# A change to a kernel

A Trainium2 kernel in raw Bass. Each change is traced through the code before it is run; then its result is given, and at the end why.

## The inputs

From the reference program:

~~~python
D_MODEL = 2048
BATCH = 1
SEQ = 512
DEPTH = 1
GRID_W = 64
ROPE_THETA = 10000.0
RMS_EPS = 1e-6
Q_BLOCK = 128
N_HEADS_A = 8
N_KV_A = 2
HEAD_DIM_A = 128
GROUPS_A = N_HEADS_A // N_KV_A
N_HEADS_B = 8
Q_LORA = 512
KV_LORA = 512
NOPE_DIM_B = 128
ROPE_DIM_B = 64
V_DIM_B = 128
QK_DIM_B = NOPE_DIM_B + ROPE_DIM_B
D_FF = ((8 * D_MODEL // 3 + 255) // 256) * 256
PLE_DIM = 256
COL_SIZES = (
    N_HEADS_A * HEAD_DIM_A,
    N_KV_A * HEAD_DIM_A,
    N_KV_A * HEAD_DIM_A,
    Q_LORA,
    KV_LORA,
    ROPE_DIM_B,
    D_MODEL,
    D_MODEL,
)
IN_COLS = sum(COL_SIZES)
SPLITS = tuple(int(s) for s in np.cumsum(COL_SIZES)[:-1])
kernel_name = "hybrid_gqa_mla_gated_encoder_block"
_drawn_inputs = setup_inputs
def setup_inputs(seed: int = 0) -> dict:
    key = jax.random.key(seed)
    ks = jax.random.split(key, 32)
    f32 = jnp.float32
    def w(k, shape, fan_in):
        return jax.random.normal(k, shape, f32) * (fan_in ** -0.5)
    def gain(k, n):
        return 1.0 + 0.02 * jax.random.normal(k, (DEPTH, n), f32)
    return {
        "x": jax.random.normal(ks[0], (BATCH, SEQ, D_MODEL), f32),
        "p": jax.random.normal(ks[1], (DEPTH, BATCH, SEQ, PLE_DIM), f32),
        "g_mix": gain(ks[2], D_MODEL),
        "w_in": w(ks[3], (DEPTH, D_MODEL, IN_COLS), D_MODEL),
        "q_norm_a": gain(ks[4], HEAD_DIM_A),
        "k_norm_a": gain(ks[5], HEAD_DIM_A),
        "q_a_norm": gain(ks[6], Q_LORA),
        "w_q_b": w(ks[7], (DEPTH, Q_LORA, N_HEADS_B * QK_DIM_B), Q_LORA),
        "kv_a_norm": gain(ks[8], KV_LORA),
        "w_kv_b": w(ks[9], (DEPTH, KV_LORA, N_HEADS_B * (NOPE_DIM_B + V_DIM_B)), KV_LORA),
        "w_a_out": w(ks[10], (DEPTH, N_HEADS_A * HEAD_DIM_A, D_MODEL), N_HEADS_A * HEAD_DIM_A),
        "w_b_out": w(ks[11], (DEPTH, N_HEADS_B * V_DIM_B, D_MODEL), N_HEADS_B * V_DIM_B),
        "w_o": w(ks[12], (DEPTH, D_MODEL, D_MODEL), D_MODEL),
        "g_ffn": gain(ks[13], D_MODEL),
        "w_gate_up": w(ks[14], (DEPTH, D_MODEL, 2 * D_FF), D_MODEL),
        "w_down": w(ks[15], (DEPTH, D_FF, D_MODEL), D_FF),
        "g_ple": gain(ks[16], D_MODEL),
        "w_ple_gate": w(ks[17], (DEPTH, D_MODEL, D_MODEL), D_MODEL),
        "w_ple_proj": w(ks[18], (DEPTH, PLE_DIM, D_MODEL), PLE_DIM),
        "g_ple_post": gain(ks[19], D_MODEL),
        "g_final": 1.0 + 0.02 * jax.random.normal(ks[20], (D_MODEL,), f32),
    }
def setup_inputs(seed=0):
    import zlib
    import numpy as np
    out = dict(_drawn_inputs(seed))
    spreads = {}
    factors = {'g_mix': 8.0,
     'q_norm_a': 8.0,
     'k_norm_a': 8.0,
     'q_a_norm': 8.0,
     'kv_a_norm': 8.0,
     'g_ffn': 4.1,
     'g_ple': 64.0,
     'g_ple_post': 55.248,
     'g_final': 8.263}
    for name, (base, spread) in spreads.items():
        noise = np.random.default_rng([zlib.crc32(name.encode()), seed]).standard_normal(out[name].shape)
        drawn = base * np.exp(spread * noise) if base else spread * noise
        out[name] = __import__('jax').numpy.asarray(drawn.astype(out[name].dtype))
    for name, factor in factors.items():
        out[name] = (out[name] * factor).astype(out[name].dtype)
    return out
~~~

## The kernel

This version passes the check below. Parts that the changes do not touch are left out, as marked.

~~~python
from contextlib import ExitStack
import numpy as np
import concourse.bass as bass
from concourse import mybir
F32 = mybir.dt.float32
F32R = mybir.dt.float32r
ALU = mybir.AluOpType
ACT = mybir.ActivationFunctionType
AX_X = mybir.AxisListType.X
P = 128
SEQ = 512
D = 2048
KD = D // P
HEADS, KV_HEADS, HD = 8, 2, 128
GROUP = HEADS // KV_HEADS
LORA = 512
KL = LORA // P
ROPE_B = 64
QK_B = 128 + ROPE_B
D_FF = 5632
CHUNKS = D_FF // 512
PLE = 256
EPS = 1e-6
GRID_W = 64
THETA = 10000.0
COLS = 256
KP = 4
RAW = 4
HL = 2
C_Q, C_K, C_V = 0, 1024, 1280
C_CQ, C_CKV, C_KR = 1536, 2048, 2560
C_GA, C_GB = 2688, 4736
N_QKV, N_GATE = 0, 28
N_LAT = N_GATE + 8 * 8
N_B = N_LAT + 16
N_MERGE = N_B + 16
N_WO = N_MERGE + 32
N_FF = N_WO + 32
N_FF_LOOP = N_FF + 4
N_FF_LAST = N_FF_LOOP + 24 * (CHUNKS - 1)
N_E = N_FF_LAST + 12
N_D = N_E + 4
N_PLE = N_D + 8
N_END = N_PLE + 32
G_GATE = 7
G_LAT = G_GATE + 16
G_B = G_LAT + 4
G_MERGE = G_B + 16
G_WO = G_MERGE + 16
G_FF = G_WO + 8
G_FF_LOOP = G_FF + 1
G_FF_LAST = G_FF_LOOP + 12 * (CHUNKS - 1)
G_E = G_FF_LAST + 3
G_D = G_E + 8
G_PLE = G_D + 8
G_END = G_PLE + 8
G_MIX, G_FFN, G_PLEN, G_POST, G_FIN, G_QA, G_KVA, G_QN, G_KN = 0, 16, 32, 48, 64, 80, 84, 88, 89
GAINS = 90
OP_Q, OP_KR, OP_B = 4, 12, 13
def build(nc, xT, pT, gains, tables, mats, w_in, w_qb, w_kvb, w_a, w_b, w_o, w_gu, w_dn, w_pg, w_pp, outT):
    with ExitStack() as ctx:
        def sb(name, shape, dt=F32):
            return ctx.enter_context(nc.sbuf_tensor(name, shape, dt))
        def sem(name):
            return ctx.enter_context(nc.semaphore(name))
        raw = sb("raw", [P, RAW, KP, COLS])
        w_hi = sb("w_hi", [P, HL, KP, COLS], F32R)
        w_lo = sb("w_lo", [P, HL, KP, COLS], F32R)
        res = sb("res", [P, KD, SEQ])
        tmp = sb("tmp", [P, 4, SEQ])
        tab = sb("tab", [P, 4, SEQ])
        acc = sb("acc", [P, SEQ])
        rstd = sb("rstd", [P, 3, SEQ])
        cm = sb("cm", [P, 4, P])
        gn = sb("gn", [P, GAINS])
        eps = sb("eps", [P, 1])
        negmax = sb("negmax", [P, 4])
        psumrow = sb("psumrow", [P, 4])
        rrow = sb("rrow", [P, 4])
        r0 = sb("r0", [P, 8, 2, SEQ], F32R)
        r1 = sb("r1", [P, 8, 2, SEQ], F32R)
        r3 = sb("r3", [P, 8, 2, SEQ], F32R)
        with nc.sbuf_tensor("r2", [P, 8, 2, SEQ], F32R) as r2:
            pass
        emb = sb("emb", [P, KD, SEQ])
        ident, ones, swap_a, swap_b = (cm[:, i, :] for i in range(4))
        ps = ctx.enter_context(nc.psum_tensor("ps", [P, 8, SEQ], F32))
        gates = nc.dram_tensor("gates", [2, KD, P, SEQ], F32, kind="Internal").ap()
        raw_in = [sem(f"raw_in{i}") for i in range(RAW)]
        w_hi_done, w_lo_done, piece_used = sem("w_hi_done"), sem("w_lo_done"), sem("piece_used")
        emptied = sem("emptied")
        x_in = [sem(f"x_in{i}") for i in range(4)]
        x_first = sem("x_first")
        x_again = [sem(f"x_again{i}") for i in range(2)]
        gains_in, mats_in, tables_in, p_in = sem("gains_in"), sem("mats_in"), sem("tables_in"), sem("p_in")
        gate_in = [sem(f"gate_in{i}") for i in range(2)]
        gate_out = [sem(f"gate_out{i}") for i in range(2)]
        u_hi, u_lo = sem("u_hi"), sem("u_lo")
        sq_done, acc_done, tot_done = sem("sq_done"), sem("acc_done"), sem("tot_done")
        log_done, root_done, refine, rstd_done = sem("log_done"), sem("root_done"), sem("refine"), sem("rstd_done")
        hsq, htot, hlog, hroot = sem("hsq"), sem("htot"), sem("hlog"), sem("hroot")
        hrefine, hnorm = sem("hrefine"), sem("hnorm")
        swapped, by_cos, by_sin, roped = sem("swapped"), sem("by_cos"), sem("by_sin"), sem("roped")
        v_turned, op_hi, op_lo = sem("v_turned"), sem("op_hi"), sem("op_lo")
        scores, max_done, exp_done, rsum_done, p_done = (sem("scores"), sem("max_done"), sem("exp_done"),
                                                         sem("rsum_done"), sem("p_done"))
        p_turned, pt_hi, pt_lo, pv_done = sem("p_turned"), sem("pt_hi"), sem("pt_lo"), sem("pv_done")
        o_hi, o_lo = sem("o_hi"), sem("o_lo")
        gate_sig = sem("gate_sig")
        mrg_sum, mrg_hi, mrg_lo = sem("mrg_sum"), sem("mrg_hi"), sem("mrg_lo")
        ff_act, ff_mul, ff_hi, ff_lo = sem("ff_act"), sem("ff_mul"), sem("ff_hi"), sem("ff_lo")
        emb_group, emb_normed = sem("emb_group"), sem("emb_normed")
        tail_tile, tail_emptied, tail_mul, tail_res = (sem("tail_tile"), sem("tail_emptied"), sem("tail_mul"),
                                                       sem("tail_res"))
        pg_sig, pg_mul, pg_res, gained = sem("pg_sig"), sem("pg_mul"), sem("pg_res"), sem("gained")
        fin_dve, tail_sq, out_done = sem("fin_dve"), sem("tail_sq"), sem("out_done")
        set_done = sem("set_done")
        def u_tile(k):
            return (r0 if k < 8 else r1)[:, k % 8]
        def m_tile(k):
            return (r1 if k < 8 else r2)[:, k % 8]
        def as_2_by_512(slot):
            return slot.rearrange("p k c -> p (k c)").rearrange("p (k c) -> p k c", k=2)
        def sums(norm):
            return tab[:, 3, :] if norm == 4 else acc[:]
        def ff_pair(g):
            return (g - G_FF + 2) % 4
        def n_tile(k):
            return (r3 if k < 8 else r0)[:, k % 8]
        K_A, V_A, Q_A = [r2[:, 0], r2[:, 1]], [r2[:, 2], r2[:, 3]], r2[:, 4]
        PT_A = [r2[:, 5], r2[:, 6], r2[:, 7]]
        Q_B, PE_B, K_B, V_B, KR_B = (r1[:, i] for i in range(5))
        PT_B = [r1[:, 5], r1[:, 6], r1[:, 7]]
        PT_BANK = [4, 5, 7, 4]
        P_T = [r1[:, 4], r1[:, 5]]
        PROB = 8
        GATE_IN = [12, 8]
        LAST = N_PLE + 28
        LAST_HI, LAST_LO = r1[:, 0:4], r1[:, 4:8]
        TAIL_PAIR = [2 * ff_pair(G_PLE + 7), 2 * ff_pair(G_PLE + 8)]
        TAIL_SUM = [2 * ff_pair(G_PLE + 9), 2 * ff_pair(G_PLE + 10)]
        HALF = [slice(0, 256), slice(256, 512)]
        def as_4_by_256(slot):
            return slot.rearrange("p k c -> p (k c)").rearrange("p (k c) -> p k c", k=4)
        block = ctx.enter_context(nc.Block())
        @block.sync
        def _(sp):
            def load(n, j, w, k0, col, cols=COLS):
                src = w[k0 * P:(k0 + KP) * P, :].rearrange("(k p) c -> p k c", p=P)[:, :, bass.ds(col, cols)]
                if not isinstance(n, int) or n >= RAW:
                    sp.wait_ge(w_lo_done, n - RAW + 1)
                sp.dma_start(raw[:, j, :, 0:cols], src).then_inc(raw_in[j], 16)
            x_v = xT.rearrange("(k p) s -> p k s", p=P)
            load(0, 0, w_in, 0, C_K)
            sp.dma_start(res[:, 0:2, :], x_v[:, 0:2, :]).then_inc(x_first, 16)
            sp.dma_start(res[:, 2:4, :], x_v[:, 2:4, :]).then_inc(x_in[0], 16)
            load(1, 1, w_in, 4, C_K)
# ... lines 158 to 161 left out
            sp.dma_start(res[:, 12:16, :], x_v[:, 12:16, :]).then_inc(x_in[3], 16)
            sp.dma_start(cm[:], mats).then_inc(mats_in, 16)
            n = 4
            for col in [C_V, C_KR, C_Q, C_Q + 256, C_Q + 512, C_Q + 768]:
# ... lines 166 to 209 left out
            def group4(n, w, col):
                for j in range(4):
                    load(n + j, j, w, 4 * j, col)
            def down_rows(n, row):
                for d in range(8):
                    src = w_dn[bass.ds(row, 512), d * COLS:(d + 1) * COLS].rearrange("(k p) c -> p k c", p=P)
                    sp.wait_ge(w_lo_done, n + d - RAW + 1)
                    sp.dma_start(raw[:, d % 4], src).then_inc(raw_in[d % 4], 16)
# ... lines 218 to 245 left out
        def _(pe):
            mm = nc.tensor.matmul
            def product(out, hi, lo, x, start, stop):
                mm(out, hi, x[:, 0, :], start=start, stop=False)
                mm(out, hi, x[:, 1, :], start=False, stop=False)
                return mm(out, lo, x[:, 0, :], start=False, stop=stop)
            def piece(n, j, bank, xs, first, last, tiles=2, before=None):
                pe.wait_ge(w_lo_done, n + 1)
                s = j % HL
                for k, x in enumerate(xs):
                    if before:
                        before(k)
                    for t in range(tiles):
                        i = product(ps[:, bank + t, :], w_hi[:, s, k, P * t:P * t + P], w_lo[:, s, k, P * t:P * t + P],
                                    x, first and k == 0, last and k == len(xs) - 1)
                i.then_inc(piece_used, 1)
            def free(g, lag=2):
                if not isinstance(g, int) or g >= lag:
                    pe.wait_ge(emptied, g - lag + 1)
            def total(norm, bank):
                pe.wait_ge(acc_done, [16, 20, 24, 40, 56, 72][norm])
                mm(ps[:, bank, :], ones, sums(norm), start=True, stop=True).then_inc(tot_done, 1)
            def head_total(m):
                pe.wait_ge(hsq, m + 1)
                mm(ps[:, 7:8, :], ones, res[:, 13:14, :], start=True, stop=True).then_inc(htot, 1)
            def head_swap(m, tile):
                pe.wait_ge(hnorm, m + 1)
                mm(ps[:, 7:8, :], swap_a, tile, start=True, stop=True).then_inc(swapped, 1)
            def turn_v(tile, bank):
                for kt in range(4):
                    i = nc.tensor.transpose(ps[:, bank, kt * P:(kt + 1) * P], tile[:, kt * P:(kt + 1) * P], ident)
                i.then_inc(v_turned, 1)
            def score(n, q_ops, k_ops, need):
                def part(q, qo, ko, start, stop):
                    return product(ps[:, 4 + q, :], qo[:, 0, q * P:(q + 1) * P], qo[:, 1, q * P:(q + 1) * P],
                                   ko, start, stop)
                pe.wait_ge(op_lo, need)
                for q in (range(4) if len(q_ops) == 1 else (0, 1, 3, 2)):
                    if q == 2 and not (isinstance(n, int) and n == 0):
                        pe.wait_ge(o_lo, n)
                    i = part(q, q_ops[0], k_ops[0], True, len(q_ops) == 1)
                    if len(q_ops) == 1:
                        i.then_inc(scores, 1)
                if len(q_ops) == 2:
                    pe.wait_ge(op_lo, need + 1)
                    for q in range(4):
                        part(q, q_ops[1], k_ops[1], False, True).then_inc(scores, 1)
            def turn_p(n, kt):
                if kt == 0:
                    pe.wait_ge(p_done, n * 4 + 4)
                if kt == 3:
                    pe.wait_ge(pt_lo, n * 4 + 1)
                for q in range(4):
                    i = nc.tensor.transpose(ps[:, PT_BANK[kt], q * P:(q + 1) * P],
                                            res[:, PROB + q, kt * P:(kt + 1) * P], ident)
                i.then_inc(p_turned, 1)
            def weigh(n, kt, v, pt):
                pe.wait_ge(pt_lo, n * 4 + kt + 1)
                product(ps[:, 6, :], v[:, 0, kt * P:(kt + 1) * P], v[:, 1, kt * P:(kt + 1) * P], pt[kt % 3],
                        kt == 0, kt == 3).then_inc(pv_done, 1)
            def u_pieces(j):
                return [u_tile(4 * j + k) for k in range(4)]
            def in_group(g, after=None, tiles=2):
                free(g)
                for j in range(4):
                    def tile_ready(k, j=j):
                        pe.wait_ge(u_lo, 4 * j + k + 1)
                    piece(4 * g + j, j, 2 * (g % 2), u_pieces(j), j == 0, j == 3, tiles,
                          tile_ready if g == 0 else None)
                    for step in (after or {}).get(j, []):
                        step()
            in_group(0)
            def first_total():
                pe.wait_ge(mats_in, 16)
                total(0, 7)
            in_group(1, {1: [first_total]})
# ... lines 322 to 327 left out
            def next_total(m):
                pe.wait_ge(by_sin, m)
                head_total(m)
            in_group(5, {0: [lambda: next_total(1)], 2: [lambda: head_swap(1, k1)],
                         3: [lambda: turn_v(res[:, 11, :], 5)]})
            in_group(6, {0: [lambda: next_total(2)], 2: [lambda: head_swap(2, q0)]})
            def gqa_head(h, kv, more):
                b = h * 8 + N_GATE
                score(h, [Q_A], [K_A[kv]], h + 5)
                free(h * 2 + G_GATE)
                piece(b, 0, 2, u_pieces(0), True, False)
                piece(b + 1, 1, 2, u_pieces(1), False, False)
                if more:
                    pe.wait_ge(exp_done, h * 4 + 4)
                    head_total(h + 3)
                piece(b + 2, 2, 2, u_pieces(2), False, False)
                piece(b + 3, 3, 2, u_pieces(3), False, True)
                if more:
                    head_swap(h + 3, res[:, bass.ds(h + 1, 1), :])
                turn_p(h, 0)
                turn_p(h, 1)
                free(h * 2 + G_GATE + 1)
                piece(b + 4, 4, 0, u_pieces(0), True, False)
                weigh(h, 0, V_A[kv], PT_A)
                if more:
                    pe.wait_ge(by_sin, h + 4)
                turn_p(h, 2)
                turn_p(h, 3)
                piece(b + 5, 5, 0, u_pieces(1), False, False)
                weigh(h, 1, V_A[kv], PT_A)
                weigh(h, 2, V_A[kv], PT_A)
                weigh(h, 3, V_A[kv], PT_A)
                piece(b + 6, 6, 0, u_pieces(2), False, False)
                piece(b + 7, 7, 0, u_pieces(3), False, True)
            gqa_head(0, 0, True)
            with pe.Fori(1, GROUP) as h:
                gqa_head(h, 0, True)
            with pe.Fori(GROUP, HEADS - 1) as h:
                gqa_head(h, 1, True)
            gqa_head(HEADS - 1, 1, False)
            def pe_swap(m, src, bank):
                mm(ps[:, bank, :], swap_b, src, start=True, stop=True).then_inc(swapped, 1)
            for g in range(4):
                free(G_LAT + g)
# ... lines 372 to 377 left out
            def mla_q(h, odd):
                free(h * 2 + G_B)
                piece(h * 2 + N_B, 0, 2, [r2[:, k] for k in range(4)], True, True, tiles=1 if odd else 2)
            def mla_kv(h, before=None):
                free(h * 2 + G_B + 1)
                piece(h * 2 + N_B + 1, 1, 0, [r2[:, 4 + k] for k in range(4)], True, True, before=before)
            def mla_swap(pair):
                pe.wait_ge(emptied, pair * 4 + G_B + 1)
                pe_swap(pair + 11, res[:, 1, :], 2)
            def mla_turn_v(h):
                pe.wait_ge(emptied, h * 2 + G_B + 2)
                turn_v(res[:, 3, :], 0)
            pe.wait_ge(u_lo, 20)
            mla_q(0, False)
            def first_kv(k):
                pe.wait_ge(u_lo, 21 + k)
                if k == 2:
                    pe.wait_ge(by_sin, 11)
                    total(2, 7)
                    mla_swap(0)
# ... lines 398 to 400 left out
            def mla_head(h, odd, between):
                n = h + HEADS
                rows = slice(ROPE_B, P) if odd else slice(0, ROPE_B)
                score(n, [Q_B, PE_B[rows]], [K_B, KR_B[rows]], h * 4 + OP_B + 2)
                between()
                turn_p(n, 0)
                turn_p(n, 1)
                turn_p(n, 2)
# ... lines 409 to 411 left out
                def up():
                    pe.wait_ge(by_sin, pair + 12)
                    mla_q(h + 1, not odd)
                    pe.wait_ge(op_lo, h * 4 + OP_B + 4)
                    mla_kv(h + 1)
# ... lines 417 to 428 left out
            def merge_group(pair, b, outputs_ready=None):
                free(pair * 2 + G_MERGE + b)
                r = (r3, r0)[b]
                for j in range(2):
                    if outputs_ready:
                        outputs_ready(j)
                    piece(pair * 4 + N_MERGE + 2 * b + j, j, 2 * (1 - b), [r[:, 4 * j + k] for k in range(4)],
                          j == 0, j == 1)
            def first_a():
                pe.wait_ge(o_lo, HEADS)
                pe.wait_ge(by_sin, 15)
                merge_group(0, 0)
# ... lines 441 to 444 left out
            def outputs_ready(j):
                pe.wait_ge(o_lo, HEADS + 4 * j + 4)
# ... lines 447 to 464 left out
            def n_group(g, n, pair):
                free(g, 4)
                for j in range(4):
                    piece(n + j, j, 2 * pair, [n_tile(4 * j + k) for k in range(4)], j == 0, j == 3)
            def down(g, n, pair0, need):
                pe.wait_ge(ff_lo, need)
                for d in range(8):
                    free(g + d, 4)
                    piece(n + d, d, 2 * ((pair0 + d) % 4), [r1[:, k] for k in range(4)], True, True)
            pe.wait_ge(op_lo, OP_B + 4 * HEADS)
            for j in range(4):
# ... lines 476 to 483 left out
            def next_and_down(c):
                n_group(c * 12 + G_FF + 4, c * 24 + N_FF_LOOP + 12, 2)
                down(c * 12 + G_FF + 5, c * 24 + N_FF_LOOP + 16, 3, c * 2 + 2)
                n_group(c * 12 + G_FF + 13, c * 24 + N_FF_LOOP + 24, 3)
                n_group(c * 12 + G_FF + 14, c * 24 + N_FF_LOOP + 28, 0)
                n_group(c * 12 + G_FF + 15, c * 24 + N_FF_LOOP + 32, 1)
# ... lines 490 to 517 left out
            def last_tile(th, t, step=None):
                for j in range(4):
                    if step and j == 3:
                        step()
                    if th == 0 and t == 0:
                        pe.wait_ge(w_lo_done, LAST + j + 1)
                    hi, lo = as_4_by_256(LAST_HI[:, j]), as_4_by_256(LAST_LO[:, j])
                    for k in range(4):
                        i = product(ps[:, TAIL_PAIR[th] + t, HALF[th]], hi[:, k, P * t:P * t + P],
                                    lo[:, k, P * t:P * t + P], n_tile(4 * j + k)[:, :, HALF[th]],
                                    j == 0 and k == 0, j == 3 and k == 3)
                i.then_inc(tail_tile, 1)
            def half_total(th):
                pe.wait_ge(emptied, G_PLE + 6 + th)
                pe.wait_ge(acc_done, 86)
                out = ps[:, TAIL_SUM[th], HALF[th]]
                mm(out, ones, sums(6)[:, HALF[th]], start=True, stop=False)
                pe.wait_ge(tail_sq, 2 * th + 1)
                mm(out, ones, tab[:, 0, HALF[th]], start=False, stop=False)
                pe.wait_ge(tail_sq, 2 * th + 2)
                mm(out, ones, tab[:, 1, HALF[th]], start=False, stop=True).then_inc(tot_done, 1)
            free(G_PLE + 7, 4)
            last_tile(0, 0)
# ... lines 541 to 546 left out
        def _(act):
            def copy(out, in_, scale=1.0):
                return nc.scalar.activation(out, in_, ACT.Copy, scale=scale)
            def whi(n, j):
                count = (n - j) * 4 + 16
                act.wait_ge(raw_in[j], count)
                if isinstance(n, int) and n >= LAST:
                    act.wait_ge(piece_used, N_D + 8)
                    copy(as_4_by_256(LAST_HI[:, j]), raw[:, j]).then_inc(w_hi_done, 1)
                    return
                if not isinstance(n, int) or n >= HL:
                    act.wait_ge(piece_used, n - HL + 1)
                copy(w_hi[:, j % HL], raw[:, j]).then_inc(w_hi_done, 1)
            def square(s, tile, sq, need, count):
                act.wait_ge(need, count)
                if s >= 2:
                    act.wait_ge(acc_done, s - 1)
                nc.scalar.activation(sq[:, s % 2, :], tile, ACT.Square).then_inc(sq_done, 1)
            def root(turn, bank, dst, width, t=slice(0, SEQ)):
                act.wait_ge(tot_done, turn + 1)
                nc.scalar.activation(rstd[:, dst, t], ps[:, bank, t], ACT.Ln, scale=1.0 / width,
                                     bias=eps[:]).then_inc(log_done, 1)
                act.wait_ge(log_done, turn + 1)
                nc.scalar.activation(rstd[:, dst, t], rstd[:, dst, t], ACT.Exp, scale=-0.5).then_inc(root_done, 1)
            sq_a = tmp[:, 2:4, :]
            sq_b = tab[:, 0:2, :]
            def head_square(m, tile, need, count):
                act.wait_ge(need, count)
                nc.scalar.activation(res[:, 13:14, :], tile, ACT.Square).then_inc(hsq, 1)
            def head_root(m):
                act.wait_ge(htot, m + 1)
                if not isinstance(m, int) or m > 0:
                    act.wait_ge(roped, m)
                nc.scalar.activation(res[:, 14, :], ps[:, 7, :], ACT.Ln, scale=1.0 / HD,
                                     bias=eps[:]).then_inc(hlog, 1)
                act.wait_ge(hlog, m + 1)
                nc.scalar.activation(res[:, 14, :], res[:, 14, :], ACT.Exp, scale=-0.5).then_inc(hroot, 1)
            def op_split(out, in_, scale=1.0, ops=1):
                copy(out[:, 0, :], in_, scale).then_inc(op_hi, ops)
            SA, SB = float(HD) ** -0.5, float(QK_B) ** -0.5
            def exps(n):
                for q in range(4):
                    act.wait_ge(max_done, n * 4 + q + 1)
                    if q == 0 and not (isinstance(n, int) and n == 0):
                        act.wait_ge(p_turned, n * 4)
                    nc.scalar.activation(res[:, PROB + q, :], ps[:, 4 + q, :], ACT.Exp, bias=negmax[:, q:q + 1],
                                         accum_out=psumrow[:, q:q + 1]).then_inc(exp_done, 1)
            def pt_split(n, kt, pt):
                act.wait_ge(p_turned, n * 4 + kt + 1)
                if kt == 3:
                    act.wait_ge(pv_done, n * 4 + 1)
                elif kt == 0 and not (isinstance(n, int) and n == 0):
                    act.wait_ge(pv_done, n * 4)
                copy(pt[kt % 3][:, 0, :], ps[:, PT_BANK[kt], :]).then_inc(pt_hi, 1)
            def o_split(n, out):
                act.wait_ge(pv_done, n * 4 + 4)
                copy(out, ps[:, 6:7, :]).then_inc(o_hi, 1)
            def ln_exp_table():
                nc.scalar.preload_act_table_set("natural_log_exp_and_others")
            act.dma_start(gn[:], gains).then_inc(gains_in, 16)
            ln_exp_table()
            def x_square(k):
                square(k, res[:, k, :], sq_a, u_hi, k + 1)
            for j in range(4):
# ... lines 611 to 616 left out
                for k in range(4 * j, 4 * j + 4):
                    if k == 2:
                        act.wait_ge(x_in[0], 16)
                    copy(u_tile(k)[:, 0, :], res[:, k, :], gn[:, G_MIX + k:G_MIX + k + 1]).then_inc(u_hi, 1)
                if j:
                    x_square(2 * j - 2)
# ... lines 623 to 653 left out
            def gate_sigmoid(h, branch):
                t = tmp[:, 2 * branch:2 * branch + 2, :]
                act.wait_ge(emptied, h * 2 + G_GATE + branch + 1)
                nc.scalar.activation(t, t, ACT.Sigmoid).then_inc(gate_sig, 1)
                act.wait_ge(gate_sig, h * 2 + branch + 1)
                act.dma_start(gates[branch].rearrange("k p s -> p k s")[:, bass.ds(h * 2, 2), :],
                              t).then_inc(gate_out[branch], 16)
            def gqa_head(h, kv, more):
                b = h * 8 + N_GATE
                ln_exp_table()
                exps(h)
                if more:
                    head_square(h + 3, res[:, bass.ds(h + 1, 1), :], hnorm, h + 3)
                whi(b + 2, 2)
                whi(b + 3, 3)
                if more:
                    head_root(h + 3)
                whi(b + 4, 0)
                whi(b + 5, 1)
                pt_split(h, 0, PT_A)
                pt_split(h, 1, PT_A)
                if more:
                    act.wait_ge(roped, h + 4)
                    op_split(Q_A, res[:, 15, :], SA)
# ... lines 678 to 681 left out
                whi(b + 7, 3)
                o_split(h, r3[:, bass.ds(h, 1), 0, :])
                whi(b + 8, 0)
                whi(b + 9, 1)
                gate_sigmoid(h, 1)
            gqa_head(0, 0, True)
            with act.Fori(1, GROUP) as h:
                gqa_head(h, 0, True)
            with act.Fori(GROUP, HEADS - 1) as h:
                gqa_head(h, 1, True)
            gqa_head(HEADS - 1, 1, False)
            ln_exp_table()
            act.wait_ge(gate_out[1], 16 * HEADS)
            for g in range(4):
# ... lines 696 to 699 left out
                for t in range(2):
                    k = 2 * g + t
                    act.wait_ge(emptied, G_LAT + g + 1)
                    copy(r2[:, k, 0, :], tmp[:, t, :], gn[:, G_QA + k:G_QA + k + 1]).then_inc(u_hi, 1)
                    square(16 + k, tmp[:, t, :], sq_a, emptied, G_LAT + g + 1)
            act.wait_ge(roped, 11)
            op_split(KR_B, res[:, 6, :])
            def mla_q_split(h):
                act.wait_ge(emptied, h * 2 + G_B + 1)
                act.wait_ge(scores, h * 4 + 4 * HEADS)
                op_split(Q_B, res[:, 0, :], SB)
            def mla_k_split(h, odd):
                act.wait_ge(emptied, h * 2 + G_B + 2)
                op_split(K_B, res[:, 2, :], ops=2 if odd else 1)
            def mla_pe_split(pair):
                act.wait_ge(roped, pair + 12)
                op_split(PE_B, res[:, 6, :], SB)
            def mla_v_split(h):
                act.wait_ge(v_turned, h + 3)
                act.wait_ge(pv_done, h * 4 + 4 * HEADS)
                op_split(V_B, ps[:, 0, :])
# ... lines 721 to 748 left out
            def merge_a(pair):
                whi(pair * 4 + N_MERGE + 2, 2)
                whi(pair * 4 + N_MERGE + 3, 3)
            def merge_b(pair, out):
                whi(pair * 4 + N_MERGE + 4, 0)
                whi(pair * 4 + N_MERGE + 5, 1)
                act.wait_ge(mrg_sum, pair + 1)
                copy(out, tmp[:, 0:2, :]).then_inc(mrg_hi, 1)
            exps(15)
            whi(N_MERGE + 2, 2)
# ... lines 759 to 772 left out
            for g in range(8):
                for j in range(4):
                    whi(N_WO + 4 * g + 2 + j, (2 + j) % 4)
                for t in range(2):
                    k = 2 * g + t
                    act.wait_ge(emptied, G_WO + g + 1)
                    copy(n_tile(k)[:, 0, :], res[:, k, :], gn[:, G_FFN + k:G_FFN + k + 1]).then_inc(u_hi, 1)
                    square(24 + k, res[:, k, :], sq_b, emptied, G_WO + g + 1)
            def ff_gate(g):
                act.wait_ge(emptied, g + 1)
                nc.scalar.activation(tmp[:, 0:2, :], tmp[:, 0:2, :], ACT.Silu).then_inc(ff_act, 1)
            def ff_hidden(e, half, down_before):
                act.wait_ge(ff_mul, e + 1)
                act.wait_ge(piece_used, down_before)
                copy(r1[:, 2 * half:2 * half + 2, 0, :], tmp[:, 2:4, :]).then_inc(ff_hi, 1)
            def four(n):
                for j in range(4):
                    whi(n + 2 + j, (2 + j) % 4)
# ... lines 791 to 795 left out
            for k in range(2):
                copy(P_T[k][:, 0, :], tab[:, 2 + k, :]).then_inc(u_hi, 1)
            def chunk(c, last):
                b, g = c * 24 + N_FF_LOOP, c * 12 + G_FF
# ... lines 800 to 821 left out
            def three_squares(slot):
                for i in range(3 * slot, min(3 * slot + 3, 32)):
                    k, g = i % 16, (G_E if i < 16 else G_D) + i % 16 // 2
                    square(40 + i, emb[:, k, :] if i < 16 else res[:, k, :], sq_b, emptied, g + 1)
            with act.Fori(0, CHUNKS - 1) as c:
                chunk(c, False)
            chunk(CHUNKS - 1, True)
            ln_exp_table()
            for d in range(8):
                whi(N_D + d + 2, (2 + d) % 4)
                three_squares(3 + d)
                for t in range(2):
                    k = 2 * d + t
                    act.wait_ge(emptied, G_D + d + 1)
                    copy(n_tile(k)[:, 0, :], res[:, k, :], gn[:, G_PLEN + k:G_PLEN + k + 1]).then_inc(u_hi, 1)
            def after_gate(g):
                for k in (2 * g, 2 * g + 1):
                    square(72 + k, res[:, k, :], sq_b, pg_res, g + 1)
                for k in (2 * g, 2 * g + 1):
                    copy(emb[:, k, :], res[:, k, :], gn[:, G_FIN + k:G_FIN + k + 1]).then_inc(gained, 1)
            for g in range(8):
                b = N_PLE + 4 * g
# ... lines 844 to 858 left out
            def tail_sigmoid(th, t):
                act.wait_ge(tail_emptied, 2 * th + t + 1)
                x = tmp[:, t, HALF[th]]
                nc.scalar.activation(x, x, ACT.Sigmoid).then_inc(pg_sig, 1)
            def tail_square(th, t):
                act.wait_ge(tail_res, 2 * th + t + 1)
                act.wait_ge(acc_done, 86)
                nc.scalar.activation(tab[:, t, HALF[th]], res[:, 14 + t, HALF[th]], ACT.Square).then_inc(tail_sq, 1)
            for th in range(2):
# ... lines 868 to 872 left out
                for k in (14, 15):
                    copy(emb[:, k, HALF[th]], res[:, k, HALF[th]], gn[:, G_FIN + k:G_FIN + k + 1]).then_inc(gained, 1)
                root(6 + th, TAIL_SUM[th], 0, D, HALF[th])
                if th == 0:
                    nc.scalar.preload_act_table(ACT.Sigmoid)
        @block.vector
        def _(dve):
            tt = nc.vector.tensor_tensor
            sq_b = tab[:, 0:2, :]
            stt = nc.vector.scalar_tensor_tensor
            def wlo(n, j):
                dve.wait_ge(w_hi_done, n + 1)
                if isinstance(n, int) and n >= LAST:
                    dve.wait_ge(piece_used, N_D + 8)
                    tt(as_4_by_256(LAST_LO[:, j]), raw[:, j], as_4_by_256(LAST_HI[:, j]),
                       ALU.subtract).then_inc(w_lo_done, 1)
                    return
                tt(w_lo[:, j % HL], raw[:, j], w_hi[:, j % HL], ALU.subtract).then_inc(w_lo_done, 1)
            def four(n):
                for j in range(4):
                    wlo(n + 2 + j, (2 + j) % 4)
            def both(r):
                return rstd[:, r:r + 1, :].broadcast_to([P, 2, SEQ])
            def empty(out, bank, r, n):
                dve.wait_ge(piece_used, n + 1)
                tt(out, ps[:, bank:bank + 2, :], both(r), ALU.mult).then_inc(emptied, 1)
            def refined(r, w, total_of, width, log, root, turn, count, done):
                base = turn * (4 if done is count else 3)
                dve.wait_ge(log, turn + 1)
                nc.vector.tensor_scalar(w, total_of, 1.0 / width, EPS, ALU.mult, ALU.add).then_inc(count, 1)
                dve.wait_ge(root, turn + 1)
                dve.wait_ge(count, base + 1)
                tt(w, w, r, ALU.mult).then_inc(count, 1)
                dve.wait_ge(count, base + 2)
                stt(w, w, -0.5, r, ALU.mult, ALU.mult).then_inc(count, 1)
                dve.wait_ge(count, base + 3)
                stt(r, w, 1.5, r, ALU.add, ALU.mult).then_inc(done, 1)
            def recip(turn, norm, bank, r, width, t=slice(0, SEQ)):
                refined(rstd[:, r, t], sums(norm)[:, t], ps[:, bank, t], width, log_done, root_done, turn, refine,
                        rstd_done)
                dve.wait_ge(rstd_done, turn + 1)
            def gain_lo(out, in_, gain, n):
                dve.wait_ge(u_hi, n + 1)
                stt(out[:, 1, :], in_, gn[:, gain:gain + 1], out[:, 0, :], ALU.mult, ALU.subtract).then_inc(u_lo, 1)
            def head_norm(m, tile, gain):
                refined(res[:, 14, :], res[:, 13, :], ps[:, 7, :], HD, hlog, hroot, m, hrefine, hrefine)
                dve.wait_ge(hrefine, m * 4 + 4)
                stt(tile, tile, gn[:, gain:gain + 1], res[:, 14:15, :], ALU.mult, ALU.mult).then_inc(hnorm, 1)
            def rotate(m, tile, cs, tc, ts_, rows, before, bank=7):
                if not isinstance(before, int) or before:
                    dve.wait_ge(op_hi, before)
                    dve.wait_ge(op_lo, before)
                tt(tc, tile, tab[0:rows, cs:cs + 1, :], ALU.mult).then_inc(by_cos, 1)
                dve.wait_ge(swapped, m + 1)
                tt(ts_, ps[0:rows, bank:bank + 1, :], tab[0:rows, cs + 1:cs + 2, :], ALU.mult).then_inc(by_sin, 1)
                dve.wait_ge(by_cos, m + 1)
                dve.wait_ge(by_sin, m + 1)
                tt(tc, tc, ts_, ALU.add).then_inc(roped, 1)
            def op_split(idx, out, in_, scale=None, ops=1):
                dve.wait_ge(op_hi, idx + ops)
                if scale is None:
                    tt(out[:, 1, :], in_, out[:, 0, :], ALU.subtract).then_inc(op_lo, ops)
                else:
                    stt(out[:, 1, :], in_, scale, out[:, 0, :], ALU.mult, ALU.subtract).then_inc(op_lo, 1)
            SA, SB = float(HD) ** -0.5, float(QK_B) ** -0.5
            def softmax(n):
                for q in range(4):
                    dve.wait_ge(scores, n * 4 + q + 1)
                    nc.vector.tensor_reduce(negmax[:, q:q + 1], ps[:, 4 + q, :], AX_X, ALU.max,
                                            negate=True).then_inc(max_done, 1)
                for q in range(4):
                    dve.wait_ge(exp_done, n * 4 + q + 1)
                    nc.vector.reciprocal(rrow[:, q:q + 1], psumrow[:, q:q + 1]).then_inc(rsum_done, 1)
                    dve.wait_ge(rsum_done, n * 4 + q + 1)
                    nc.vector.tensor_scalar(res[:, PROB + q, :], res[:, PROB + q, :], rrow[:, q:q + 1], None,
                                            ALU.mult).then_inc(p_done, 1)
            def pt_split(n, kt, pt):
                dve.wait_ge(pt_hi, n * 4 + kt + 1)
                tt(pt[kt % 3][:, 1, :], ps[:, PT_BANK[kt], :], pt[kt % 3][:, 0, :], ALU.subtract).then_inc(pt_lo, 1)
            def o_split(n, out):
                dve.wait_ge(o_hi, n + 1)
                tt(out[:, :, 1, :], ps[:, 6:7, :], out[:, :, 0, :], ALU.subtract).then_inc(o_lo, 1)
            nc.vector.memset(eps[:], EPS).then_inc(set_done, 1)
            dve.wait_ge(gains_in, 16)
            for k in range(KD):
                if k % 4 == 0:
                    wlo(k // 4, k // 4)
                gain_lo(u_tile(k), res[:, k, :], G_MIX + k, k)
            for n in range(4, 8):
                wlo(n, n % 4)
            recip(0, 0, 7, 0, D)
            dve.wait_ge(sq_done, 16)
            dve.wait_ge(u_lo, 16)
            empty(res[:, 8:10, :], 0, 0, 3)
            wlo(8, 0)
            wlo(9, 1)
            empty(res[:, 10:12, :], 2, 0, 7)
            four(8)
            dve.wait_ge(piece_used, 12)
            tt(res[:, 12, :], ps[:, 0, :], rstd[:, 0, :], ALU.mult).then_inc(emptied, 1)
            four(12)
            empty(res[:, 0:2, :], 2, 0, 15)
            dve.wait_ge(tables_in, 16)
            dve.wait_ge(emptied, 4)
            for m, (t, gain) in enumerate(((8, G_KN), (9, G_KN), (0, G_QN))):
                b = 16 + 4 * m
                wlo(b + 2, 2)
                head_norm(m, res[:, t:t + 1, :], gain)
                wlo(b + 3, 3)
                wlo(b + 4, 0)
                dve.wait_ge(hnorm, m + 1)
                rotate(m, res[:, t:t + 1, :], 0, res[:, 15:16, :], res[:, 14:15, :], P, 2 * m)
                dve.wait_ge(roped, m + 1)
                op_split(2 * m, [K_A[0], K_A[1], Q_A][m], res[:, 15, :], SA if m == 2 else None)
                wlo(b + 5, 1)
                if m < 2:
                    op_split(2 * m + 1, V_A[m], ps[:, 4 + m, :])
                empty(res[:, 2 + 2 * m:4 + 2 * m, :], 2 * (m % 2), 0, b + 3)
            def gate_group(h, branch, n):
                if not isinstance(h, int) or h > 0:
                    dve.wait_ge(gate_out[branch], h * 16)
                empty(tmp[:, 2 * branch:2 * branch + 2, :], 2 - 2 * branch, 0, n)
            def gqa_head(h, kv, more):
                b = h * 8 + N_GATE
                tile = res[:, bass.ds(h + 1, 1), :] if more else None
                softmax(h)
                wlo(b + 2, 2)
                wlo(b + 3, 3)
                if more:
                    head_norm(h + 3, tile, G_QN)
                wlo(b + 4, 0)
                wlo(b + 5, 1)
                if more:
                    dve.wait_ge(hnorm, h + 4)
                    rotate(h + 3, tile, 0, res[:, 15:16, :], res[:, 14:15, :], P, h + 5)
                pt_split(h, 0, PT_A)
                pt_split(h, 1, PT_A)
                gate_group(h, 0, b + 3)
                if more:
                    dve.wait_ge(roped, h + 4)
                    op_split(h + 5, Q_A, res[:, 15, :], SA)
                wlo(b + 6, 2)
                pt_split(h, 2, PT_A)
                pt_split(h, 3, PT_A)
                wlo(b + 7, 3)
                o_split(h, r3[:, bass.ds(h, 1)])
                wlo(b + 8, 0)
                wlo(b + 9, 1)
                gate_group(h, 1, b + 7)
            gqa_head(0, 0, True)
            with dve.Fori(1, GROUP) as h:
                gqa_head(h, 0, True)
            with dve.Fori(GROUP, HEADS - 1) as h:
                gqa_head(h, 1, True)
            gqa_head(HEADS - 1, 1, False)
            dve.wait_ge(gate_out[0], 16 * HEADS)
            for g in range(4):
# ... lines 1030 to 1045 left out
            def mla_q(h, odd):
                dve.wait_ge(op_hi, h * 4 + OP_B)
                dve.wait_ge(op_lo, h * 4 + OP_B)
                if odd:
                    dve.wait_ge(piece_used, h * 2 + N_B + 1)
                    tt(res[:, 0, :], ps[:, 2, :], rstd[:, 1, :], ALU.mult).then_inc(emptied, 1)
                else:
                    empty(res[:, 0:2, :], 2, 1, h * 2 + N_B)
            def mla_kv(h):
                empty(res[:, 2:4, :], 0, 2, h * 2 + N_B + 1)
            def mla_rotate(pair):
                dve.wait_ge(emptied, pair * 4 + G_B + 1)
                rotate(pair + 11, res[:, 1:2, :], 2, res[:, 6:7, :], res[:, 7:8, :], P, pair * 8 + OP_B, 2)
            def mla_q_lo(h):
                dve.wait_ge(emptied, h * 2 + G_B + 1)
                op_split(h * 4 + OP_B, Q_B, res[:, 0, :], SB)
            def mla_k_lo(h, odd):
                dve.wait_ge(emptied, h * 2 + G_B + 2)
                op_split(h * 4 + OP_B + 1, K_B, res[:, 2, :], ops=2 if odd else 1)
            def mla_pe_lo(pair):
                dve.wait_ge(roped, pair + 12)
                op_split(pair * 8 + OP_B + 2, PE_B, res[:, 6, :], SB)
            def mla_v_lo(h):
                op_split(h * 4 + OP_B + 3, V_B, ps[:, 0, :])
# ... lines 1070 to 1104 left out
            def gated(out, bank, gate, n):
                dve.wait_ge(piece_used, n + 1)
                tt(out, ps[:, bank:bank + 2, :], gate, ALU.mult).then_inc(emptied, 1)
            def merge_a(pair, s):
                n = pair * 4 + N_MERGE
                if isinstance(pair, int) and pair == 0:
                    wlo(n + 2, 2)
                    for kt in range(3):
# ... lines 1113 to 1121 left out
            def merge_b(pair, s, out):
                n = pair * 4 + N_MERGE
                wlo(n + 4, 0)
                wlo(n + 5, 1)
                gated(tmp[:, 2:4, :], 0, res[:, GATE_IN[s] + 2:GATE_IN[s] + 4, :], n + 3)
                dve.wait_ge(mrg_hi, pair + 1)
                tt(out[:, :, 1, :], tmp[:, 0:2, :], out[:, :, 0, :], ALU.subtract).then_inc(mrg_lo, 1)
            softmax(15)
            merge_a(0, 0)
# ... lines 1131 to 1139 left out
            def add_residual(d, pair, n):
                dve.wait_ge(piece_used, n + 1)
                r = res[:, 2 * d:2 * d + 2, :]
                tt(r, ps[:, 2 * pair:2 * pair + 2, :], r, ALU.add).then_inc(emptied, 1)
            for g in range(8):
                four(N_WO + 4 * g)
# ... lines 1146 to 1150 left out
            def ff_lo_part(e, half):
                dve.wait_ge(ff_hi, e + 1)
                tt(r1[:, 2 * half:2 * half + 2, 1, :], tmp[:, 2:4, :], r1[:, 2 * half:2 * half + 2, 0, :],
                   ALU.subtract).then_inc(ff_lo, 1)
            four(N_FF)
            recip(3, 3, 3, 0, D)
            empty(tmp[:, 0:2, :], 4, 0, N_FF + 3)
            def chunk(c, last):
                b, g = c * 24 + N_FF_LOOP, c * 12 + G_FF
                four(b)
                if isinstance(c, int) and c == 0:
                    dve.wait_ge(p_in, 16)
                    for k in range(2):
                        dve.wait_ge(u_hi, 41 + k)
                        tt(P_T[k][:, 1, :], tab[:, 2 + k, :], P_T[k][:, 0, :], ALU.subtract).then_inc(u_lo, 1)
                else:
                    dve.wait_ge(ff_lo, c * 2)
# ... lines 1168 to 1188 left out
                else:
                    for i in range(4):
# ... lines 1191 to 1193 left out
                        for e in (2 * i, 2 * i + 1):
# ... lines 1195 to 1198 left out
                            bank = 2 * ff_pair(G_E + e)
                            nc.vector.tensor_copy(emb[:, 2 * e:2 * e + 2, :],
                                                  ps[:, bank:bank + 2, :]).then_inc(emptied, 1)
            chunk(0, False)
# ... lines 1203 to 1226 left out
            def tail_empty(th, t):
                dve.wait_ge(tail_tile, 2 * th + t + 1)
                tt(tmp[:, t, HALF[th]], ps[:, TAIL_PAIR[th] + t, HALF[th]], rstd[:, 2, HALF[th]],
                   ALU.mult).then_inc(tail_emptied, 1)
            def tail_add(th, t):
                m = 2 * th + t
                dve.wait_ge(pg_sig, 8 + m)
                dve.wait_ge(emb_normed, 16)
                x, r = tmp[:, t, HALF[th]], res[:, 14 + t, HALF[th]]
                tt(x, x, emb[:, 14 + t, HALF[th]], ALU.mult).then_inc(tail_mul, 1)
                dve.wait_ge(tail_mul, m + 1)
                tt(r, r, x, ALU.add).then_inc(tail_res, 1)
            def finish(th, i):
                dve.wait_ge(gained, 14 if i < 3 else 16 + 2 * th)
                e = emb[:, 4 * i:4 * i + 4, HALF[th]]
                tt(e, e, rstd[:, 0:1, HALF[th]].broadcast_to([P, 4, 256]), ALU.mult).then_inc(fin_dve, 1)
            for t in range(2):
                tail_empty(0, t)
# ... lines 1245 to 1259 left out
            def add_square(s, first, norm, sq):
                out = sums(norm)
                pool.wait_ge(sq_done, s + 1)
                if s == first:
                    if norm == 4:
                        pool.wait_ge(u_lo, 42)
                    elif norm:
                        pool.wait_ge(rstd_done, 4 if norm == 5 else norm)
                    nc.gpsimd.tensor_copy(out, sq[:, s % 2, :]).then_inc(acc_done, 1)
                else:
                    pool.wait_ge(acc_done, s)
                    nc.gpsimd.tensor_tensor(out, out, sq[:, s % 2, :], ALU.add).then_inc(acc_done, 1)
# ... lines 1272 to 1303 left out
INPUTS = ["xT", "pT", "gains", "tables", "mats", "w_in", "w_qb", "w_kvb", "w_a", "w_b", "w_o", "w_gu", "w_dn",
# ... lines 1305 to 1318 left out
def matrices():
    out = np.zeros((P, 4, P), np.float32)
    i = np.arange(P)
    out[i, 0, i] = 1.0
    out[:, 1, :] = 1.0
    out[i, 2, i ^ (HD // 4)] = 1.0
    out[i, 3, i ^ (ROPE_B // 4)] = 1.0
    return out
def query_columns():
    out = []
    for h in range(0, HEADS, 2):
        a, b = np.arange(QK_B) + h * QK_B, np.arange(QK_B) + (h + 1) * QK_B
        out += [a, b[P:], b[:P]]
    return np.concatenate(out)
def kernel(**inputs):
# ... lines 1334 to 1348 left out
    args = [nc.dram_tensor(k, given[k].shape, F32, kind="ExternalInput").ap() for k in INPUTS]
    out = nc.dram_tensor("outT", (D, SEQ), F32, kind="ExternalOutput").ap()
# ... lines 1351 to 1354 left out
~~~

## The check

Each version is built for the chip and then run in the instruction-level simulator with its race detector on. The run must end, and the outputs must be finite and agree with the reference within bounds. A version can fail by a data race, a semaphore race, a deadlock, NaN or inf, wrong values, a read of memory that it has not written, or a refusal by the build. The simulator fills memory that was never written with NaN and refuses most reads of bytes that still belong to an earlier tile. The race detector takes semaphore waits and drains, with what follows from them, as order. Queue order serves between TensorE's matmuls and transposes, except in the row-tile case below; on another engine it does not order a compute instruction's write after an earlier compute instruction's read, whatever the distance. It also counts as data races, when nothing orders them, two engines on one PSUM bank and 32-partition quadrant, reads included; two matmuls from different row tiles of one tiling mode into one bank and quadrant; and two Pool instructions in which different Q7 cores both read or both write the same 16 partitions, the cores being counted from each operand's start partition. A wait on an engine's compute instruction covers its earlier compute instructions. Most reads of SBUF or PSUM bytes last written under another tensor's name are refused, padding included.

## Change 1, to the kernel above

~~~diff
--- before.py
+++ after.py
@@ -77,6 +77,8 @@
         negmax = sb("negmax", [P, 4])
         psumrow = sb("psumrow", [P, 4])
         rrow = sb("rrow", [P, 4])
+        sq_parts = sb("sq_parts", [P, 2, SEQ], F32R)
+        ones_r = sb("ones_r", [P, P], F32R)
         r0 = sb("r0", [P, 8, 2, SEQ], F32R)
         r1 = sb("r1", [P, 8, 2, SEQ], F32R)
         r3 = sb("r3", [P, 8, 2, SEQ], F32R)
@@ -99,6 +101,7 @@
         sq_done, acc_done, tot_done = sem("sq_done"), sem("acc_done"), sem("tot_done")
         log_done, root_done, refine, rstd_done = sem("log_done"), sem("root_done"), sem("refine"), sem("rstd_done")
         hsq, htot, hlog, hroot = sem("hsq"), sem("htot"), sem("hlog"), sem("hroot")
+        hsq_hi, hsq_lo, ones_set = sem("hsq_hi"), sem("hsq_lo"), sem("ones_set")
         hrefine, hnorm = sem("hrefine"), sem("hnorm")
         swapped, by_cos, by_sin, roped = sem("swapped"), sem("by_cos"), sem("by_sin"), sem("roped")
         v_turned, op_hi, op_lo = sem("v_turned"), sem("op_hi"), sem("op_lo")
@@ -266,8 +269,11 @@
                 pe.wait_ge(acc_done, [16, 20, 24, 40, 56, 72][norm])
                 mm(ps[:, bank, :], ones, sums(norm), start=True, stop=True).then_inc(tot_done, 1)
             def head_total(m):
-                pe.wait_ge(hsq, m + 1)
-                mm(ps[:, 7:8, :], ones, res[:, 13:14, :], start=True, stop=True).then_inc(htot, 1)
+                if isinstance(m, int) and m == 0:
+                    pe.wait_ge(ones_set, 1)
+                pe.wait_ge(hsq_lo, m + 1)
+                mm(ps[:, 7, :], ones_r[:], sq_parts[:, 0, :], start=True, stop=False)
+                mm(ps[:, 7, :], ones_r[:], sq_parts[:, 1, :], start=False, stop=True).then_inc(htot, 1)
             def head_swap(m, tile):
                 pe.wait_ge(hnorm, m + 1)
                 mm(ps[:, 7:8, :], swap_a, tile, start=True, stop=True).then_inc(swapped, 1)
@@ -573,6 +579,8 @@
             def head_square(m, tile, need, count):
                 act.wait_ge(need, count)
                 nc.scalar.activation(res[:, 13:14, :], tile, ACT.Square).then_inc(hsq, 1)
+                act.wait_ge(hsq, m + 1)
+                copy(sq_parts[:, 0:1, :], res[:, 13:14, :]).then_inc(hsq_hi, 1)
             def head_root(m):
                 act.wait_ge(htot, m + 1)
                 if not isinstance(m, int) or m > 0:
@@ -914,6 +922,9 @@
             def gain_lo(out, in_, gain, n):
                 dve.wait_ge(u_hi, n + 1)
                 stt(out[:, 1, :], in_, gn[:, gain:gain + 1], out[:, 0, :], ALU.mult, ALU.subtract).then_inc(u_lo, 1)
+            def head_square_lo(m):
+                dve.wait_ge(hsq_hi, m + 1)
+                tt(sq_parts[:, 1, :], res[:, 13, :], sq_parts[:, 0, :], ALU.subtract).then_inc(hsq_lo, 1)
             def head_norm(m, tile, gain):
                 refined(res[:, 14, :], res[:, 13, :], ps[:, 7, :], HD, hlog, hroot, m, hrefine, hrefine)
                 dve.wait_ge(hrefine, m * 4 + 4)
@@ -953,6 +964,8 @@
                 dve.wait_ge(o_hi, n + 1)
                 tt(out[:, :, 1, :], ps[:, 6:7, :], out[:, :, 0, :], ALU.subtract).then_inc(o_lo, 1)
             nc.vector.memset(eps[:], EPS).then_inc(set_done, 1)
+            dve.wait_ge(mats_in, 16)
+            nc.vector.tensor_copy(ones_r[:], ones).then_inc(ones_set, 1)
             dve.wait_ge(gains_in, 16)
             for k in range(KD):
                 if k % 4 == 0:
@@ -974,11 +987,14 @@
             empty(res[:, 0:2, :], 2, 0, 15)
             dve.wait_ge(tables_in, 16)
             dve.wait_ge(emptied, 4)
+            head_square_lo(0)
             for m, (t, gain) in enumerate(((8, G_KN), (9, G_KN), (0, G_QN))):
                 b = 16 + 4 * m
                 wlo(b + 2, 2)
                 head_norm(m, res[:, t:t + 1, :], gain)
                 wlo(b + 3, 3)
+                if m < 2:
+                    head_square_lo(m + 1)
                 wlo(b + 4, 0)
                 dve.wait_ge(hnorm, m + 1)
                 rotate(m, res[:, t:t + 1, :], 0, res[:, 15:16, :], res[:, 14:15, :], P, 2 * m)
@@ -996,6 +1012,8 @@
                 b = h * 8 + N_GATE
                 tile = res[:, bass.ds(h + 1, 1), :] if more else None
                 softmax(h)
+                if more:
+                    head_square_lo(h + 3)
                 wlo(b + 2, 2)
                 wlo(b + 3, 3)
                 if more:
~~~

### Trace

1. The hunks, in order.
   - Allocation: `sq_parts` [P, 2, SEQ] F32R (4096 bytes per partition) and `ones_r` [P, P] F32R (512 bytes).
   - Semaphores: `hsq_hi`, `hsq_lo`, `ones_set`.
   - PE `head_total`: waits on `hsq_lo`, and on `ones_set` for m = 0. Two F32R matmuls into bank 7 replace one fp32 matmul.
   - ACT `head_square`: waits for its own `hsq`, then copies `res[:, 13]` to `sq_parts[:, 0]`.
   - DVE: new `head_square_lo` writes `sq_parts[:, 1]`.
   - DVE start: waits on `mats_in`, copies `ones` to `ones_r`.
   - DVE prologue: `head_square_lo(0)` before the loop, and `head_square_lo(m + 1)` after `wlo(b + 3)` for m < 2.
   - DVE `gqa_head`: `head_square_lo(h + 3)` after `softmax(h)` if `more`.

2. Space, in bytes per partition.
   - raw 16384, w_hi and w_lo 16384, res 32768, tmp 8192, tab 8192: 81920.
   - acc 2048, rstd 6144, cm 2048, gn 360, eps 4, three [P, 4] rows 48: 92572.
   - r0, r1, r3 98304: 190876. r2 is released before `emb`, whose size is the same 32768: 223644.
   - The change adds 4608: 228252. Rounding gn, eps and the rows up to 32 bytes adds 100: 228352.
   - The Trainium skill's SBUF page gives 224 KiB = 229376 active, with 16 KiB normally taken for descriptor scratch. The old total already exceeds 212992 and passes, so that carveout cannot be in force in full.
   - Against 229376 there remain 1024 bytes. It fits, narrowly.

3. Can `r2` and `emb` stop overlapping? Both new tensors come before r0, so they shift r0, r1, r3 and the r2/emb pair together. `emb` still takes the freed range with r2's exact size.

4. `ones_r`: who writes it before PE reads it? `nc.vector.tensor_copy(ones_r[:], ones).then_inc(ones_set, 1)` follows `dve.wait_ge(mats_in, 16)`. The `mats` DMA is issued by SP after early loads; `load` waits only when `n >= RAW`, and those printed are n = 0 and 1. `n = 4` follows the DMA, so the hidden loads are 2 and 3. SP therefore does not need DVE to reach it. PE waits `ones_set` at m = 0 and nothing rewrites `ones_r`. The value 1.0 survives any rounding.

5. Legality of the matmuls. Stationary [128, 128] F32R, moving [128, 512] F32R, output 512 fp32 in bank 7, one full bank. Both operands share one dtype, as in `product`. `start=True` on the first clears bank 7, and the second accumulates. PE program order puts nothing between them, so no other group intrudes. `sq_parts[:, 0]` has ACT as writer and `[:, 1]` has DVE; both are SBUF writes in the form the operand splits use.

6. Values. hi is the rounded square and lo is `res[:, 13] - hi`. The sum against ones restores the square to well beyond one reduced-precision rounding. The later `refined` reads the bank-7 total and overwrites `res[:, 13]`, and gets the same quantity as before.

7. ACT's own read after write: Square increments `hsq` to m + 1, and `act.wait_ge(hsq, m + 1)` precedes the copy. `hsq` has only this incrementer, so the threshold is exact at m = 0, at 5 inside a loop, and at 9 for h = 6.

8. Does DVE read `res[:, 13]` and `sq_parts[:, 0]` safely? `hsq_hi >= m + 1` comes from the copy, and waiting on it covers the earlier Square. Then `refined` writes `res[:, 13]` on DVE after DVE's own read; queue order alone would not serve. The chain is `hsq_lo` m + 1, PE total, `htot`, ACT Ln, `hlog`, and `dve.wait_ge(log, turn + 1)`. The write is ordered after the read.

9. Reuse of the single buffer. Take h = 1, m = 4. `head_square(4)` waits `hnorm >= 4`, the completion of `head_norm(3)`. That one needed `hlog` 4, hence `htot` 4, hence PE finished reading both halves for m = 3, and DVE's earlier subtract is covered too. ACT may overwrite slot 0. DVE overwrites slot 1 after `hsq_hi >= 5`, which inherits the same order. For m = 1 and 2 the call lies in ACT's left-out prologue, so its argument is not visible. ACT must run `head_root(m)` after `htot` m + 1 before a next square can properly follow, which orders PE's reads. The next square already had to follow DVE's use of `res[:, 13]` in `refined`, which lies after the new subtract. The same need covers the new DVE reads.

10. Bank 7. PE's write for h starts after `exp_done >= h*4 + 4`, so ACT's exponent reads are over; DVE's max reads precede those through `max_done`. The new wait only makes the write later. ACT's Ln and DVE's `refined` read bank 7 after `htot`, now attached to the second matmul, which completes after the first. No engine pair meets there.

11. Deadlock in `gqa_head`, h = 0, b = 28.
    - PE: score(0), pieces 28 and 29, wait exp_done 4, then hsq_lo 4.
    - DVE: softmax(0) to its end needs scores and exponents only; then `head_square_lo(3)` needs hsq_hi 4.
    - ACT: exps(0), then head_square(3) on hnorm 3, given by the prologue. The copy raises hsq_hi to 4.
    - PE pieces 28 and 29 need w_lo_done 29 and 30. The prologue at m = 2 issues wlo(28) and wlo(29), both before this point.
    - ACT whi(30) comes after head_square and needs piece 28 only.
    
    No cycle. At h = 3, b = 52, m = 6, the same counts shift by 24 and 3. At h = 7 `more` is false on all three engines, so the last index is 9 everywhere.

12. Prologue, m = 0. DVE reaches `head_square_lo(0)` after `four(12)` (wlo 14 to 17) and the empty of piece 15. `next_total(1)` sits in group 5 and `next_total(2)` in group 6; the m = 0 total's place in the omitted groups is not printed. If it sits in group 4, pieces 16 and 17 have their weights already and no cycle forms. The old `head_norm(0)` waited just one `wlo(18)` later for work downstream of the same square, so the wait moved earlier by one weight split.

13. Prologue, m = 1. DVE: wlo(18), head_norm(0), wlo(19), wait hsq_hi 2, and only then wlo(20), rotate(0), op_split(0). Could ACT's head_square(1) sit behind `roped` 1 or whi(22)? Either would close a cycle, since whi(22) needs piece 20 and hence wlo(20). That ACT order is in lines 623 to 653, left out. No printed line puts it there. whi(20) and whi(21) before it would be harmless, since they need pieces 18 and 19, whose lows are already issued. PE asks `head_total(1)` after piece 20 and by_sin 1; DVE does not wait for PE's total before producing those. At m = 2, DVE waits after wlo(23) with the same shape.

14. Semaphore races: `hsq_hi`, `hsq_lo` and `ones_set` each have one incrementing engine, in order, and none is cleared. `mats_in` gets one DMA's 16, so a second waiter is unambiguous.

15. Weighing. Space leaves 1024 bytes, and the hidden ACT placement in the prologue is the possible hang. The riskiest new access is the overwrite of `sq_parts` while PE may read it, closed by `act.wait_ge(need, count)` on `hnorm`. No printed line yields a failure. The forecast is a pass.

Verdict before the run: it passes the check (chance of passing: 77 in 100).

### Result

The version was refused by the build.

~~~text
AssertionError: ran out of SBUF while allocating tensor r2 (dt.float32r[128, 8, 2, 512]); need 32768B, have 32608B (base=196736, top=229344)
  line 1369, in kernel: build(nc, *args, out)
  line 85, in build: with nc.sbuf_tensor("r2", [P, 8, 2, SEQ], F32R) as r2:
~~~

## Trying a fix

The message says that `r2` needs 32768 bytes per partition while 32608 lie between base 196736 and top 229344: 160 too few. Step 2 took 229376 as the limit. The listed tensors before `r2` come to 92572, plus 4608 for `sq_parts` and `ones_r`, plus 98304 for `r0`, `r1` and `r3`: 195484. The printed base is 1252 higher through reservation and padding, where the trace allowed 100. Without the change the base would be 192128, and 37216 would remain. The 4096 bytes of `sq_parts` set it off. A repair must place the halves in existing F32R memory. `r3[:, 7]` has that shape and receives its own data only in `o_split` at h = 7, after the last head total, m = 9. `r2[:, 0]` to `r2[:, 7]` are all taken. Separately, step 13's wait moves to the iteration's end, where ACT likely cannot need DVE work still to come.

~~~diff
--- before.py
+++ after.py
@@ -78,9 +78,9 @@
         psumrow = sb("psumrow", [P, 4])
         rrow = sb("rrow", [P, 4])
-        sq_parts = sb("sq_parts", [P, 2, SEQ], F32R)
         ones_r = sb("ones_r", [P, P], F32R)
         r0 = sb("r0", [P, 8, 2, SEQ], F32R)
         r1 = sb("r1", [P, 8, 2, SEQ], F32R)
         r3 = sb("r3", [P, 8, 2, SEQ], F32R)
+        sq_parts = r3[:, 7]
         with nc.sbuf_tensor("r2", [P, 8, 2, SEQ], F32R) as r2:
             pass
@@ -994,6 +994,4 @@
                 head_norm(m, res[:, t:t + 1, :], gain)
                 wlo(b + 3, 3)
-                if m < 2:
-                    head_square_lo(m + 1)
                 wlo(b + 4, 0)
                 dve.wait_ge(hnorm, m + 1)
@@ -1005,4 +1003,6 @@
                     op_split(2 * m + 1, V_A[m], ps[:, 4 + m, :])
                 empty(res[:, 2 + 2 * m:4 + 2 * m, :], 2 * (m % 2), 0, b + 3)
+                if m < 2:
+                    head_square_lo(m + 1)
             def gate_group(h, branch, n):
                 if not isinstance(h, int) or h > 0:
~~~

The base falls by 4096 to 192640, leaving 36704 bytes for `r2` and then `emb`. The write of `r3[:, 7]` at h = 7 waits for `pv_done` 32, after PE's last head total and hence after DVE's subtract. The moved wait still precedes the next `head_norm`, and PE reaches that total only after piece b + 4. What remains is the unprinted ACT prologue, which could order its squares badly, and any unprinted early use of `r3`. Both look unlikely. Chance of passing: 83 in 100.

The patched version passed the check.

The run confirms that the patched version builds and passes; it was not run on a chip. The patch cures the fault and keeps the split squares. The later wait was not tested alone, guesses at ACT's left-out order and is not proven needed. "The 4096 bytes of `sq_parts` set it off" and "must place the halves" are false: either buffer alone fits. "only in `o_split`" omits `n_tile(7)`, written there later.

## Why change 1 failed

The rule is the builder's capacity check: a tensor must fit between the current base and the top, both of which the message gives. Before the change 4448 bytes were left after `r2`, and that margin protected the line. The two new buffers grow by 4608 together, while 4096 or 512 alone would have fitted. The patched version keeps `ones_r` as its only growth, which leaves 3936 after `r2`.

On a chip. The build refuses this version, so no program exists and nothing reaches a chip.

The trace in hindsight. Step 2 failed, and step 15 repeats its 1024 bytes. Its tensor sum is right, but it set that sum against 229376 as if allocation began at 0, and closed with "It fits, narrowly."

After the step's own rounding of the small tensors, the base still lies 1152 bytes higher, and the top lies 32 below the assumed limit. Those 1184 bytes turn 1024 spare into 160 short. The message does not say what the extra bytes are. The printed shapes did show that the new bytes left a margin under 0.5 percent, resting on an assumed start and top.

Step 3 took it for granted that `r2` could be placed. Step 13's question, a wait on `hsq_hi` ahead of `wlo(b + 4)` and `rotate`, stays open: the patched version moved that wait to the end of the iteration, so its pass does not show whether the earlier place would hang.

To carry over. When a change adds buffers to a nearly full SBUF, a margin of about 1 KiB computed from tensor shapes alone does not show that it fits: the allocator's base and top must be known too. Look first at whether the new bytes exceed the room the passing version had left.
